# A change to a kernel

A Trainium2 kernel in raw Bass. Each change is traced through the code before it is run; then its result is given, and at the end why.

## The inputs

From the reference program:

~~~python
D_MODEL = 1024
BATCH = 1
SEQ = 512
DEPTH = 1
HEAD_DIM = 64
DSA_HEADS = 8
DIFF_HEADS = 4
DIFF_DIM = 64
IDX_HEADS = 8
IDX_DIM = 64
TOPK_MAX = 256
D_FF = 4 * D_MODEL
ROPE_THETA = 10000.0
EPS = 1e-6
Q_BLOCK = 128
NEG = -1e30
DSA_W = DSA_HEADS * HEAD_DIM
DIFF_W = DIFF_HEADS * 2 * DIFF_DIM
MIX_W = DSA_W + DIFF_W
IN_SIZES = (DSA_W, DSA_W, DSA_W,
            IDX_HEADS * IDX_DIM, IDX_DIM, IDX_HEADS,
            DIFF_W, DIFF_W, DIFF_W)
IN_COLS = int(sum(IN_SIZES))
SPLIT_POINTS = tuple(int(v) for v in np.cumsum(IN_SIZES)[:-1])
f32 = jnp.float32
N_HEADS_ATTN = 8
N_KV_HEADS = 2
HEAD_DIM_ATTN = 64
ATTN_GROUP = N_HEADS_ATTN // N_KV_HEADS
WINDOW = 128
ATTN_BLOCK = WINDOW
N_REL_BUCKETS = 32
REL_MAX_DISTANCE = 128
N_HEADS_MLSTM = 4
HEAD_DIM_MLSTM = 128
MLSTM_CHUNK = 64
CONV_WIDTH = 5
ATTN_Q_W = N_HEADS_ATTN * HEAD_DIM_ATTN
ATTN_KV_W = N_KV_HEADS * HEAD_DIM_ATTN
MLSTM_W = N_HEADS_MLSTM * HEAD_DIM_MLSTM
MLSTM_GATE_W = 2 * 2 * N_HEADS_MLSTM
def setup_inputs(seed=0):
    out = dict(first_inputs(seed))
    for name, value in second_inputs(seed + 1).items():
        if name != "x":
            out[name + "_2"] = value
    return out
def setup_inputs(seed=0):
    import zlib
    import numpy as np
    out = dict(_drawn_inputs(seed))
    spreads = {}
    factors = {'g_post_mix': 2.721,
     'g_pre_mlp': 2.857,
     'g_post_mlp': 2.903,
     'lambda_q1': 8.0,
     'norm1_g_2': 8.0,
     'attn_q_gain_2': 8.0,
     'attn_k_gain_2': 8.0,
     'attn_sink_2': 8.0,
     'rel_bias_table_2': 2.926,
     'mlstm_conv_b_2': 64.0,
     'mlstm_out_gain_2': 8.0,
     'merge_b_2': 8.0,
     'norm2_g_2': 4.714,
     'b_router_group_2': 5.27,
     'b_router_expert_2': 7.163}
    for name, (base, spread) in spreads.items():
        noise = np.random.default_rng([zlib.crc32(name.encode()), seed]).standard_normal(out[name].shape)
        drawn = base * np.exp(spread * noise) if base else spread * noise
        out[name] = __import__('jax').numpy.asarray(drawn.astype(out[name].dtype))
    for name, factor in factors.items():
        out[name] = (out[name] * factor).astype(out[name].dtype)
    return out
~~~

## The kernel

This version passes the check below. Parts that the changes do not touch are left out, as marked.

~~~python
import math
from contextlib import ExitStack
import numpy as np
import concourse.bass as bass
from concourse import mybir
F32 = mybir.dt.float32
I32 = mybir.dt.int32
ALU = mybir.AluOpType
ACT = mybir.ActivationFunctionType
AX = mybir.AxisListType
P = 128
D = 1024
SEQ = 512
NT = SEQ // P
KT = D // P
HD = 64
D_FF = 4 * D
FT = D_FF // P
# ... lines 19 to 37 left out
def build(nc, io, out):
    ctx = ExitStack()
    with ctx:
        def sb(name, shape, dt=F32):
            return ctx.enter_context(nc.sbuf_tensor(name, shape, dt))
        def sem(name):
            return ctx.enter_context(nc.semaphore(name))
        ps = ctx.enter_context(nc.psum_tensor("ps", [P, 8, 512], F32))
# ... lines 46 to 50 left out
        hT = sb("hT", [P, KT, SEQ])
        mix = sb("mix", [P, NT, D])
        yT = sb("yT", [P, KT, SEQ])
        cbuf = sb("cbuf", [P, 8 * 516])
        stage = sb("stage", [P, 2, D])
        smb = sb("smb", [P, 4, 512])
        ptb = sb("ptb", [P, 2, 512])
# ... lines 58 to 72 left out
        ssy, stdy, rsty = col(8), col(8), col(8)
# ... lines 74 to 79 left out
        wi_rows = smb[64:72, 0, :]
        lam_in = cbuf[:, 0:4 * HD].rearrange("p (n d) -> p n d", n=4)
# ... lines 82 to 85 left out
        qaT = R[:, 6656:8704].rearrange("p (c t) -> p c t", c=4)
        kaT = R[:, 8704:10752].rearrange("p (c t) -> p c t", c=4)
# ... lines 88 to 93 stand in the diff
        qkT = R[:, 0:4096].rearrange("p (c t) -> p c t", c=8)
        vext = R[:, 4096:6160].rearrange("p (i h e) -> p i h e", i=NT, h=4)
# ... lines 96 to 102 left out
        convin = cbuf[:, :].rearrange("p (c t) -> p c t", c=8)
        merged = cbuf[:, 0:4096].rearrange("p (c t) -> p c t", c=8)
# ... lines 105 to 193 left out
        C_UP = len(chunks)
        C_DOWN = C_UP + 8
# ... lines 196 to 198 left out
        C_MERGE = C_P2 + len(chunks2)
        C_WO2 = C_MERGE + 6
        def ring_view(c, k, n):
            return ring[c % 2][:, 0:k * n].rearrange("p (k n) -> p k n", k=k)
        def gates_view(c):
            return ring_view(c, KT, 272)[:, :, 256:272]
        def kv_view(c):
            return ring_view(c, KT, 272)[:, :, 0:256]
# ... lines 207 to 209 left out
        small_load = sem("small_load")
        gb_load = sem("gb_load")
# ... lines 212 to 218 stand in the diff
        turn_src, turn_done, turn_evac = sem("turn_src"), sem("turn_done"), sem("turn_evac")
        proj_done = sem("proj_done")
# ... lines 221 to 225 left out
        exp_done, diff_done = sem("exp_done"), sem("diff_done")
        probT_done, pt_ready, pv_done = sem("probT_done"), sem("pt_ready"), sem("pv_done")
# ... lines 228 to 234 stand in the diff
        vext_done, va2_done, sig_done = sem("vext_done"), sem("va2_done"), sem("sig_done")
        sq_done, ssb_done, hstd_done, qkn_done, kdup_done = (
# ... lines 237 to 264 left out
        ov = {n: sem(f"over_{n}") for n in ("wg", "wu", "wd", "id", "gather", "store", "free")}
        y_gather = [[sem(f"y_gather{c}_{i}") for i in range(NT)] for c in range(2)]
# ... lines 267 to 274 left out
        for chunk, dst in ((5, qaT), (6, kaT)):
# ... lines 276 to 281 left out
        C_GATES = b + 4
# ... lines 283 to 311 left out
        for n in range(NT):
            lo, hi = max(0, n - 1), min(NT, n + 2)
# ... lines 314 to 334 left out
        chunk_done = {}
        for g, it_ in enumerate(G1 + G2):
# ... lines 337 to 351 stand in the diff
        @block.sync
        def _(sp):
            for i in range(NT):
                sp.dma_start(x[:, i, :], io["x"][0, i * P:(i + 1) * P, :]).then_inc(x_load[i], 16)
            def load(c, src):
                if c >= 2:
                    sp.wait_ge(*chunk_done[c - 2])
                k, n = src.shape[1], src.shape[2]
                dst = kv_view(c) if c == C_GATES else ring_view(c, k, n)
                sp.dma_start(dst, src).then_inc(ring_load[c % 2], 16)
            def up_cols(at):
                return io["w_up"][0][:, at].rearrange("(k p) c -> p k c", p=P)
            row = 0
            for name, pattern in VECS:
                src = io[name][0].rearrange(pattern, p=P)
                sp.dma_start(vec_rows[row:row + src.shape[0], :], src).then_inc(gain_load, 16)
# ... lines 368 to 374 left out
            def small_in(dst, src):
                smalls.append(dst)
                sp.dma_start(dst, src, allow_slow_non_contiguous=True).then_inc(small_load, 16)
# ... lines 378 to 387 left out
            small_in(br[:, 0:NG], bcast(io["b_router_group_2"][0]))
            small_in(br[:, NG:NG + NE], bcast(io["b_router_expert_2"][0]))
# ... lines 390 to 402 stand in the diff
                     .rearrange("(k p) c -> p k c", p=P))
            for n, src in enumerate(chunks2):
                load(C_P2 + n, src)
                if C_P2 + n == C_GATES:
                    sp.dma_start(gates_view(C_GATES), cols_of(w2, GM, 16)).then_inc(gates_load, 16)
            for half in range(2):
                c = C_MERGE + 3 * half
                load(c, cols_of(w2, MG + 512 * half, 512))
                load(c + 1, cols_of(w2, MG + D + 512 * half, 512))
                c += 2
                sp.wait_ge(*chunk_done[c - 2])
                for j, (name, sm) in enumerate((("w_branch_attn_2", ring_load[c % 2]), ("w_branch_mlstm_2", branch_load))):
                    sp.dma_start(ring[c % 2][:, j * 2048:(j + 1) * 2048].rearrange("p (k n) -> p k n", k=4),
# ... lines 416 to 424 left out
            sp.wait_ge(turn_evac, 40)
            for j in range(3):
                sp.dma_start(views[0][j], source[j][0]).then_inc(loads[j][0], 16)
            slot_free = {c % 2: chunk_done[c] for c in (C_WO2, C_WO2 + 1)}
            first = C_WO2 % 2
            for j in (2, first, 1 - first):
                sp.wait_ge(*(slot_free[j] if j < 2 else (u_done, 8)))
                if j == 1 - first:
                    sp.wait_ge(turn_evac, 48)
                sp.dma_start(views[1][j], source[j][1]).then_inc(loads[j][1], 16)
            with sp.Fori(0, NE // 2 - 1) as it:
                for s in range(2):
                    e = it * 2 + (2 + s)
                    for j, used in enumerate((ex["gub"], ex["gub"], ex["downb"])):
                        sp.wait_ge(used, it * 2 + (s + 1))
                        sp.dma_start(views[s][j], source[j][e]).then_inc(loads[j][s], 16)
            sp.wait_ge(job_ready, 1)
            sp.wait_ge(ex["downb"], NE)
            n = sp.value_load(njobs[0:1, 0:1], min_val=0, max_val=MAXJOBS)
            with sp.If(n > 0):
                with sp.Fori(0, n) as j:
                    which = sp.value_load(jobs[0:1, bass.ds(j, 1)], min_val=0, max_val=NE - 1)
                    sp.wait_ge(ov["free"], j + 1)
                    for q, nm_ in enumerate(("wg", "wu", "wd")):
                        sp.dma_start(views[0][q], source[q][which]).then_inc(ov[nm_], 16)
# ... lines 450 to 454 left out
        def _(pool):
            step = [0]
            def then(ins):
                step[0] += 1
                ins.then_inc(zero_ready, 1)
                pool.wait_ge(zero_ready, step[0])
# ... lines 461 to 538 left out
        def _(pe):
            free_when = {}
            def take(*banks):
                for b in banks:
                    if b in free_when:
                        pe.wait_ge(*free_when.pop(b))
# ... lines 545 to 548 left out
            def turn(n, tiles=range(NT)):
                for i in tiles:
                    src = (mix if n in (T_MIX, T_BR) else None)
                    if n in NORM:
                        pe.wait_ge(turn_src, 4 * NORM[n] + i + 1)
                    elif n == T_MIX:
                        pe.wait_ge(o_evac, 2 * i + 2)
                    else:
                        pe.wait_ge(o_evac, 2 * NT + i + 1)
                        pe.wait_ge(mnorm_done, i + 1)
                    for half in range(2):
                        b = turn_bank(n, i, half)
                        take(b)
                        for k in range(4):
                            f = (4 * half + k) * P
                            t = src[:, i, f:f + P] if src is not None else stage[:, i % 2, f:f + P]
                            ins = pe.transpose(ps[:, b, k * P:(k + 1) * P], t, ident[:, :])
                        ins.then_inc(turn_done, 1)
                        turns[0] += 1
                        free_when[b] = (turn_evac, turns[0])
            chunk_seen = [-1]
            def use_chunk(c):
                if c != chunk_seen[0]:
                    pe.wait_ge(ring_load[c % 2], 16 * (c // 2 + 1))
                    chunk_seen[0] = c
# ... lines 574 to 582 left out
            for g, (kind, c, j, _) in enumerate(G1):
                bank = 4 + g % 4
                use_chunk(c)
                if kind in ("rope", "ki"):
# ... lines 587 to 589 left out
                    wv = ring_view(c, KT, 512 if kind == "rope" else 72)
# ... lines 591 to 593 left out
                elif kind == "val":
                    vals += 1
                    group(bank, val_done, vals)
                    wv = ring_view(c, KT, 512)
# ... lines 598 to 657 left out
            def token_out(c0, nchunk, lhs, when, n, evacs=None):
                for half in range(2):
                    for q in range(nchunk):
                        c = c0 + half * nchunk + q
                        use_chunk(c)
                        for i in range(NT):
                            bank = 2 * i + half
                            if evacs and half == 0 and q == 0:
                                if i == 1:
                                    turn(T_MIX, [3])
                                pe.wait_ge(turn_evac, evacs + 2 * (i + 1))
                            if q == 0:
                                take(bank)
                            for k in range(8):
                                ins = pe.matmul(ps[:, bank, :], lhs(8 * q + k, i), ring_view(c, KT, 512)[:, k, :],
                                                start=(q == 0 and k == 0), stop=(q == nchunk - 1 and k == 7))
                            if q == nchunk - 1:
                                ydone[0] += 1
                                ins.then_inc(y_done, 1)
# ... lines 677 to 716 stand in the diff
                q, = pending
                pending.clear()
# ... lines 719 to 723 left out
            def gate_rows_out():
                pe.wait_ge(gate_rows, 1)
                for q in range(2):
                    take(q)
# ... lines 728 to 740 left out
            for g, (kind, c, j) in enumerate(G2):
# ... lines 742 to 744 left out
                if kind in ("conv", "qnorm", "knorm", "om"):
# ... lines 746 to 754 left out
                    wv = kv_view(c) if kind == "knorm" else ring_view(c, KT, 512)
# ... lines 756 to 758 left out
                elif kind == "vm":
# ... lines 760 to 763 left out
                    pe.wait_ge(turn_evac, 24 + 2 * (j + 1))
# ... lines 765 to 844 left out
            bo = 0
# ... lines 846 to 967 left out
            pe.sem_inc(ov["free"], 1)
            with pe.If(n > 0):
                with pe.Fori(0, n) as j:
# ... lines 971 to 988 left out
                    pe.sem_inc(ov["free"], 1)
        @block.scalar
        def _(act):
            steps = [0]
            def then(ins):
                steps[0] += 1
                ins.then_inc(ac, 1)
                act.wait_ge(ac, steps[0])
            def sumsq(i, src, out_col, done, n_done):
                act.activation(ptb[:, :, :], src, ACT.Square, accum_out=out_col).then_inc(done, 1)
                act.wait_ge(done, n_done)
            def norm(n, i):
# ... lines 1001 to 1003 left out
                else:
                    act.wait_ge(x_ready, {T_MLP: 0, T_N1: 4, T_N2: 12}[n] + i + 1)
                sumsq(i, x[:, i, :].rearrange("p (a b) -> p a b", a=2), ss[:, q:q + 1], sumsq_done, q + 1)
                act.activation(std[:, q:q + 1], ss[:, q:q + 1], ACT.Sqrt, bias=epsc[:, 0:1], scale=1.0 / D
# ... lines 1008 to 1015 stand in the diff
                for a in range(NT + 1):
                    if a < NT:
                        y_norm(e, a)
                    if a >= 1:
                        norm(n, a - 1)
# ... lines 1021 to 1027 left out
            for g, (kind, _, _, dst) in enumerate(G1):
                bank = 4 + g % 4
                if kind in ("rope", "ki"):
# ... lines 1031 to 1040 left out
                    if kind == "ki":
                        act.wait_ge(rope_done, swaps)
                        act.activation(kiT[64:128, :], kiT[0:64, :], ACT.Copy).then_inc(ki_dup, 1)
                elif kind == "val":
                    act.wait_ge(proj_done, g + 1)
                    act.activation(dst, ps[:, bank, :], ACT.Copy).then_inc(val_done, 1)
# ... lines 1047 to 1053 left out
            def attention(us):
# ... lines 1055 to 1065 left out
                def take_turned(un):
# ... lines 1067 to 1070 left out
                    act.activation(ptb[:, u % 2, 0:un["w"]], ps[:, 4 + u % 2, 0:un["w"]], ACT.Copy).then_inc(pt_ready, 1)
                for a in range(len(us) + 6):
# ... lines 1073 to 1076 left out
                    for lag, part in ((4, 0), (5, 1)):
                        if 0 <= a - lag < len(us):
                            un = units[us[a - lag]]
                            if not (un["kind"] == "diff" and un["last"]):
                                continue
                            i = un["tile"]
                            if part == 0:
# ... lines 1084 to 1088 left out
                            else:
                                act.wait_ge(o_ss, i + 1)
                                act.activation(hstd[:, 4 * i:4 * i + 4], hss[:, 4 * i:4 * i + 4], ACT.Sqrt,
# ... lines 1092 to 1105 stand in the diff
                act.activation(qkT[:, c, :], qkT[:, c, :], ACT.Silu, bias=convb[:, c:c + 1]).then_inc(qk_ready, 1)
            def head_std(q):
# ... lines 1108 to 1112 left out
            for g, (kind, _, c) in enumerate(G2):
# ... lines 1114 to 1117 left out
                if kind == "conv":
                    act.activation(convin[:, convs, 2:514], src, ACT.Copy).then_inc(conv_in, 1)
# ... lines 1120 to 1134 left out
                elif kind == "va2":
                    act.wait_ge(gates_raw, c + 1)
                    act.activation(va2[:, 2 * c:2 * c + 2, :], src[:, 0:288].rearrange("p (t n) -> p t n", t=2)[:, :, 0:P],
                                   ACT.Copy).then_inc(va2_done, 1)
# ... lines 1139 to 1147 left out
                    act.activation(kdup[64:128, 0, :], kdup[0:64, 0, :], ACT.Copy).then_inc(kdup_done, 1)
                    act.activation(kdup[0:64, 1, :], kdup[64:128, 1, :], ACT.Copy).then_inc(kdup_done, 1)
# ... lines 1150 to 1157 left out
            for r in range(8):
# ... lines 1159 to 1162 left out
                for j in range(NT):
# ... lines 1164 to 1166 left out
                    lo, hi = ((j + 1) * P, 512) if dr == 0 else (0, j * P)
# ... lines 1168 to 1241 left out
        def _(dve):
            steps = [0]
            def then(ins):
                steps[0] += 1
                ins.then_inc(dv, 1)
                dve.wait_ge(dv, steps[0])
# ... lines 1248 to 1250 left out
            def take_turned(n, i):
                for half in range(2):
# ... lines 1253 to 1256 left out
                    dst = (yT if n == T_BR else hT)[:, 4 * half:4 * half + 4, i * P:(i + 1) * P]
                    if n == T_N2 or (n == T_BR and half == 0):
                        dve.tensor_copy(dst, src).then_inc(turn_evac, 1)
                    elif n == T_BR:
                        then(dve.tensor_tensor(dst, src, bc(gcol[:, 4, 4:8], P), ALU.mult))
                        dve.tensor_tensor(dst, dst, sigT[:, :, i * P:(i + 1) * P], ALU.mult).then_inc(turn_evac, 1)
                    else:
                        gi = {T_PRE: 0, T_MIX: 1, T_MLP: 2, T_N1: 3}[n]
                        dve.tensor_tensor(dst, src, bc(gcol[:, gi, 4 * half:4 * half + 4], P), ALU.mult
                                          ).then_inc(turn_evac, 1)
# ... lines 1267 to 1288 left out
            def add_normed(e, n, i):
                q = 4 * e + i
                dve.wait_ge(ystd, q + 1)
                then(dve.reciprocal(rsty[:, q:q + 1], stdy[:, q:q + 1]))
# ... lines 1293 to 1299 stand in the diff
            dve.wait_ge(const_ready, 1)
            then(dve.memset(epsc[:, :], EPS))
            dve.wait_ge(vecs_done, 1)
            for dst, at, n in ((gcol[:, 0, :], 0, 8), (gcol[:, 2, :], 8, 8), (gcol[:, 3, :], 16, 8), (gcol[:, 4, 4:8], 24, 4),
                               (gcol[:, 5, 0:1], 28, 1), (convb[:, :], 29, 8), (mergeb[:, :], 37, 16)):
                dve.tensor_copy(dst, ps[:, 7, at:at + n])
# ... lines 1306 to 1314 left out
            dve.sem_inc(lam_dot, 1)
# ... lines 1316 to 1330 left out
            for g, (kind, _, _, dst) in enumerate(G1):
                bank = 4 + g % 4
                if kind in ("rope", "ki"):
# ... lines 1334 to 1341 left out
                    dve.tensor_tensor(d_, d_, sw, ALU.add).then_inc(rope_done, 1)
# ... lines 1343 to 1369 left out
            def attention(us):
# ... lines 1371 to 1387 left out
                def difference(un):
# ... lines 1389 to 1395 left out
                    dve.scalar_tensor_tensor(out=a_, in0=b_, scalar=den[:, dc + 1:dc + 2], in1=a_,
                                             op0=ALU.mult, op1=ALU.add).then_inc(diff_done, 1)
# ... lines 1398 to 1408 left out
                def diff_squares(un):
                    i = un["tile"]
                    dve.wait_ge(o_sq, i + 1)
                    dve.tensor_reduce(hss[:, 4 * i:4 * i + 4], stage[:, 0, 0:512].rearrange("p (h e) -> p h e", h=4),
                                      AX.X, ALU.add).then_inc(o_ss, 1)
# ... lines 1414 to 1420 left out
                for a in range(len(us) + 7):
# ... lines 1422 to 1425 left out
                    for lag, kinds, part in ((4, ("topk", "window"), outputs), (5, ("diff",), diff_squares),
                                             (6, ("diff",), diff_outputs)):
                        if 0 <= a - lag < len(us) and units[us[a - lag]]["last"] and units[us[a - lag]]["kind"] in kinds:
                            part(units[us[a - lag]])
# ... lines 1430 to 1432 left out
            def epilog(e, n):
                dve.wait_ge(gb_load, 16 * (e + 1))
                for a in range(NT + 2):
                    if a < NT:
                        add_normed(e, n, a)
                    if 0 <= a - 1 < NT:
# ... lines 1439 to 1451 stand in the diff
                dve.memset(convin[:, :, a:a + 2], 0.0)
# ... lines 1453 to 1455 left out
            dve.tensor_tensor(bline, ps[0:8, 0, :], wmask, ALU.add).then_inc(bline_ready, 1)
# ... lines 1457 to 1471 left out
            for g, (kind, _, c) in enumerate(G2):
                g += len(G1)
                bank = bank2(g)
                if kind == "va2":
                    dve.wait_ge(proj_done, g + 1)
                    gbb = gateb[:, :].unsqueeze(1).broadcast_to([P, 2, 16])
                    dve.tensor_tensor(G[:, 2 * c:2 * c + 2, :], ps[:, bank, 0:288].rearrange("p (t n) -> p t n", t=2)[:, :, P:144],
                                      gbb, ALU.add).then_inc(gates_raw, 1)
# ... lines 1480 to 1493 left out
                elif kind == "conv":
                    dve.wait_ge(conv_in, convs + 1)
                    acc = qkT[:, convs, :]
# ... lines 1497 to 1540 left out
            def weigh(r):
                for j in range(NT):
                    dve.wait_ge(qk_done, 4 * (r // 2) + j + 1)
                    lo, hi = (j * P, 512) if r % 2 == 0 else (0, (j + 1) * P)
                    if j == 0:
                        dve.wait_ge(wexp_done, 7 * (r + 1))
                    dve.scalar_tensor_tensor(out=E[:, r % 2, j, lo:hi], in0=ps[:, j, lo:hi], scalar=DM ** -0.5,
                                             in1=E[:, r % 2, j, lo:hi], op0=ALU.mult, op1=ALU.mult).then_inc(sw_done, 1)
            def head_sum(r):
# ... lines 1550 to 1558 left out
                for b_ in range(2):
                    dst = mix[:, 2 * b_:2 * b_ + 2, at]
                    tmp = stage[:, 0, b_ * 256:(b_ + 1) * 256].rearrange("p (c e) -> p c e", c=2)
# ... lines 1562 to 1579 left out
            for a in range(NT + 1):
                if a < NT:
                    dve.wait_ge(msq_done, a + 1)
                    at = 16 + 4 * a
                    dve.tensor_reduce(hss[:, at:at + 4], stage[:, a % 2, 0:512].rearrange("p (h e) -> p h e", h=4),
                                      AX.X, ALU.add).then_inc(mss_done, 1)
                if a >= 1:
# ... lines 1587 to 1590 left out
                    mv = mix[:, i, 512:1024].rearrange("p (h e) -> p h e", h=4)
                    dve.tensor_tensor(mv, mv, bc(hrs[:, at:at + 4], DM), ALU.mult).then_inc(mnorm_done, 1)
            dve.wait_ge(sig_done, 4)
            for i in range(NT):
                take_turned(T_BR, i)
# ... lines 1596 to 1609 stand in the diff
                add_half(0, i)
# ... lines 1611 to 1619 left out
            then(dve.tensor_scalar(r_place, iot[:, 0:8], -64.0, None, ALU.add))
# ... lines 1621 to 1634 left out
            dve.tensor_tensor(r_gd, gl, bc(r_gm, NG), ALU.subtract).then_inc(r_exp, 1)
# ... lines 1636 to 1641 left out
            dve.tensor_tensor(r_dv, r_v2, r_v1, ALU.subtract).then_inc(r_exp, 1)
# ... lines 1643 to 1647 left out
            dve.tensor_tensor(msel[:, 2, :, :], msel[:, 0, :, :], msel[:, 1, :, :], ALU.add).then_inc(sel_ready, 1)
# ... lines 1649 to 1793 left out
~~~

## The check

Each version is built for the chip and then run in the instruction-level simulator with its race detector on. The run must end, and the outputs must be finite and agree with the reference within bounds. A version can fail by a data race, a semaphore race, a deadlock, NaN or inf, wrong values, a read of memory that it has not written, or a refusal by the build. The simulator fills memory that was never written with NaN and refuses most reads of bytes that still belong to an earlier tile.

## Change 1, to the kernel above

~~~diff
--- before.py
+++ after.py
@@ -88,6 +88,10 @@
         vd = R[:, 10752:12800].rearrange("p (i c) -> p i c", i=NT)
         va = R[:, 12800:14848].rearrange("p (i c) -> p i c", i=NT)
         uT = R[:, 0:FT * 512].rearrange("p (f t) -> p f t", f=FT)
+        w_sum = cbuf[:, 0:4096].rearrange("p (s k c) -> p s k c", s=4, k=4)
+        h_sum = yT[:, :, :].rearrange("p (s a) (h t) -> p s (a h) t", s=4, h=2)
+        u_sum = mix[:, :, :].rearrange("p s (k t) -> p s k t", k=4)
+        y_mlp = yT[:, :, :].rearrange("p (i a) b -> p i a b", a=2)
         idx_s = cbuf[:, 0:1536].rearrange("p (i t) -> p i t", i=3)
         dmask = cbuf[:, 1536:3072].rearrange("p (i t) -> p i t", i=3)
         rbuf = cbuf[:, 3072:4096].rearrange("p (s t) -> p s t", s=2)
@@ -212,7 +216,9 @@
         gain_load, vecs_done, vecs_taken = sem("gain_load"), sem("vecs_done"), sem("vecs_taken")
         ring_load = [sem(f"ring_load{s}") for s in range(2)]
         branch_load, gates_load = sem("branch_load"), sem("gates_load")
-        down_used = sem("down_used")
+        up_prod, up_kept, up_read, u_out = sem("up_prod"), sem("up_kept"), sem("up_read"), sem("u_out")
+        w_sums, t_sums = sem("w_sums"), sem("t_sums")
+        down_prod, down_kept, down_read = sem("down_prod"), sem("down_kept"), sem("down_read")
         dv = sem("dv")
         ac = sem("ac")
         sumsq_done, std_done = sem("sumsq_done"), sem("std_done")
@@ -228,7 +234,6 @@
         o_sq, o_ss, o_std, o_evac = sem("o_sq"), sem("o_ss"), sem("o_std"), sem("o_evac")
         y_done, x_ready = sem("y_done"), sem("x_ready")
         ysumsq, ystd = sem("ysumsq"), sem("ystd")
-        up_done, up_relu, up_free = sem("up_done"), sem("up_relu"), sem("up_free")
         gates_raw, gate_abs, gate_rows = sem("gates_raw"), sem("gate_abs"), sem("gate_rows")
         conv_in, conv_done, qk_ready = sem("conv_in"), sem("conv_done"), sem("qk_ready")
         vone_done = sem("vone_done")
@@ -337,15 +342,25 @@
             chunk_done[it_[1]] = (proj_done, g + 1)
         for half in range(2):
             chunk_done[C_WO + half] = (y_done, 4 * (half + 1))
-            for q in range(4):
-                chunk_done[C_DOWN + 4 * half + q] = ((down_used, 3 * half + q + 1) if q < 3 else
-                                                     (y_done, 8 + 4 * (half + 1)))
             for br_ in range(2):
                 chunk_done[C_MERGE + 3 * half + br_] = (proj_done, len(G1) + len(G2) + 8 * half + 4 * (br_ + 1))
-            chunk_done[C_MERGE + 3 * half + 2] = (y_done, 16 + 4 * (half + 1))
-            chunk_done[C_WO2 + half] = (y_done, 24 + 4 * (half + 1))
+            chunk_done[C_MERGE + 3 * half + 2] = (y_done, 8 + 4 * (half + 1))
+            chunk_done[C_WO2 + half] = (y_done, 16 + 4 * (half + 1))
         for q in range(8):
-            chunk_done[C_UP + q] = (up_done, 4 * (q + 1))
+            chunk_done[C_UP + q] = (up_prod, 7 * (q + 1))
+            chunk_done[C_DOWN + q] = (down_prod, 7 * (q + 1))
+        PRODUCTS = ("P1", "P2", "P5", "P6", "P3", "P7", "P4")
+        READ_BY = dict(P2=1, P6=2, P3=4, P7=5, P5=6, P4=7)
+        def up_bank(c, name):
+            return (4 + 7 * c + PRODUCTS.index(name)) % 8
+        def up_bank_free(c, name):
+            p = PRODUCTS.index(name)
+            if p == 0:
+                return up_read, 7 * (c - 1)
+            if p == 1:
+                return up_kept, c
+            return up_read, 7 * (c - 1) + READ_BY[PRODUCTS[p - 1]]
+        DOWN_BANK = dict(P1=4, P2=5, P5=6, P6=7, P3=0, P7=1, P4=2)
         T_PRE, T_MIX, T_MLP, T_N1, T_BR, T_N2 = range(6)
         NORM = {T_PRE: 0, T_MLP: 1, T_N1: 2, T_N2: 3}
         block = ctx.enter_context(nc.Block())
@@ -390,13 +405,8 @@
             assert len(smalls) == N_SMALL, len(smalls)
             for c in range(2, C_UP):
                 load(c, chunks[c])
-            for n in range(2):
+            for n in range(8):
                 load(C_UP + n, up_cols(slice(n * 512, (n + 1) * 512)))
-            with sp.Fori(0, 3) as it:
-                for s in range(2):
-                    sp.wait_ge(up_done, it * 8 + 4 * (s + 1))
-                    sp.dma_start(ring_view(s, KT, 512), up_cols(bass.ds(it * 1024 + (2 + s) * 512, 512))
-                                 ).then_inc(ring_load[s], 16)
             for n in range(8):
                 half, q = n // 4, n % 4
                 load(C_DOWN + n, io["w_down"][0][q * 1024:(q + 1) * 1024, half * 512:(half + 1) * 512]
@@ -677,40 +687,82 @@
                                 free_when[bank] = when(i, half)
                                 if half == 1 and i >= 2:
                                     turn(n, [i - 2])
-                            elif i == NT - 1:
-                                ins.then_inc(down_used, 1)
             token_out(C_WO, 1, lambda k, i: hT[:, k, i * P:(i + 1) * P], lambda i, half: (x_ready, i + 1), T_MLP, evacs=8)
-            use_chunk(C_UP)
-            pe.wait_ge(turn_evac, 20)
-            for part in range(2):
-                if part == 1:
-                    pe.wait_ge(turn_evac, 24)
-                for j in range(4):
-                    if part == 0:
-                        take(4 + j)
-                    for k in range(KT):
-                        ins = pe.matmul(ps[:, 4 + j, 256 * part:256 * part + 256],
-                                        ring_view(C_UP, KT, 512)[:, k, j * P:(j + 1) * P],
-                                        hT[:, k, 256 * part:256 * part + 256], start=(k == 0), stop=(k == KT - 1))
-                    if part == 0 and j in (0, 2):
-                        turn(T_MLP, [2 + j // 2])
-                    if part == 1:
-                        ins.then_inc(up_done, 1)
-            def up_chunk(s, load, free):
-                pe.wait_ge(ring_load[s], load)
-                for j in range(4):
-                    f = 4 * s + j
-                    pe.wait_ge(up_free, free + (f + 1))
-                    for k in range(KT):
-                        ins = pe.matmul(ps[:, 4 + f % 4, :], ring_view(s, KT, 512)[:, k, j * P:(j + 1) * P],
-                                        hT[:, k, :], start=(k == 0), stop=(k == KT - 1))
-                    ins.then_inc(up_done, 1)
-            up_chunk(1, 16 * ((C_UP + 1) // 2 + 1), 0)
-            with pe.Fori(1, 4) as it:
-                for s in range(2):
-                    up_chunk(s, it * 16 + 16 * ((C_UP + s) // 2 + 1), it * 8)
-            pe.wait_ge(up_free, FT + 4)
-            token_out(C_DOWN, 4, lambda k, i: uT[:, k, i * P:(i + 1) * P], lambda i, half: (x_ready, 4 + i + 1), T_N1)
+            def up_chunk(c):
+                wv = ring_view(C_UP + c, KT, 512)
+                def product(name, lhs, rhs, between=()):
+                    bank = up_bank(c, name)
+                    if bank in free_when:
+                        take(bank)
+                    else:
+                        pe.wait_ge(*up_bank_free(c, name))
+                    for j in range(2):
+                        for k in range(4):
+                            ins = pe.matmul(ps[:, bank, 256 * j:256 * j + 256], lhs[:, k, j * P:(j + 1) * P], rhs[:, k, :],
+                                            start=(j == 0 and k == 0), stop=(j == 1 and k == 3))
+                        if len(between) > j:
+                            turn(T_MLP, [between[j]])
+                    ins.then_inc(up_prod, 1)
+                use_chunk(C_UP + c)
+                if c == 0:
+                    pe.wait_ge(turn_evac, 20)
+                product("P1", wv[:, 0:4, 0:256], hT[:, 0:4, 0:256], (2, 3) if c == 0 else ())
+                product("P2", wv[:, 4:8, 0:256], hT[:, 4:8, 0:256])
+                pe.wait_ge(w_sums, 4 * c + 1)
+                pe.wait_ge(t_sums, 1)
+                product("P5", w_sum[:, 0], h_sum[:, 0])
+                pe.wait_ge(w_sums, 4 * c + 2)
+                pe.wait_ge(t_sums, 2)
+                product("P6", w_sum[:, 1], h_sum[:, 1])
+                pe.wait_ge(w_sums, 4 * c + 3)
+                product("P3", w_sum[:, 3], hT[:, 4:8, 256:512])
+                pe.wait_ge(w_sums, 4 * c + 4)
+                pe.wait_ge(t_sums, 3)
+                product("P7", w_sum[:, 2], h_sum[:, 2])
+                pe.wait_ge(t_sums, 4)
+                product("P4", wv[:, 4:8, 256:512], h_sum[:, 3])
+            for c in range(8):
+                up_chunk(c)
+            def down_chunk(n):
+                half, q = n // 4, n % 4
+                wv = ring_view(C_DOWN + n, KT, 512)
+                lo, hi = slice(8 * q, 8 * q + 4), slice(8 * q + 4, 8 * q + 8)
+                def product(name, lhs, rhs):
+                    bank = DOWN_BANK[name]
+                    if n == 0:
+                        pe.wait_ge(*up_bank_free(8, name))
+                    elif n == 4:
+                        pe.wait_ge(*((down_kept, 1) if name == "P1" else (down_read, READ_BY[name])))
+                    for t in range(2):
+                        for k in range(4):
+                            ins = pe.matmul(ps[:, bank, 256 * t:256 * t + 256], lhs[:, k, t * P:(t + 1) * P], rhs[:, k, :],
+                                            start=(q == 0 and t == 0 and k == 0),
+                                            stop=(q == 3 and t == 1 and k == 3))
+                    ins.then_inc(down_prod, 1)
+                use_chunk(C_DOWN + n)
+                if half == 0:
+                    pe.wait_ge(u_out, 8 * (q + 1))
+                product("P1", uT[:, lo, 0:256], wv[:, 0:4, 0:256])
+                product("P2", uT[:, hi, 0:256], wv[:, 4:8, 0:256])
+                pe.wait_ge(w_sums, 32 + 4 * n + 1)
+                pe.wait_ge(t_sums, 4 + 4 * n + 1)
+                product("P5", u_sum[:, 0], w_sum[:, 0])
+                pe.wait_ge(w_sums, 32 + 4 * n + 2)
+                pe.wait_ge(t_sums, 4 + 4 * n + 2)
+                product("P6", u_sum[:, 1], w_sum[:, 1])
+                pe.wait_ge(t_sums, 4 + 4 * n + 3)
+                product("P3", u_sum[:, 3], wv[:, 4:8, 256:512])
+                pe.wait_ge(w_sums, 32 + 4 * n + 3)
+                pe.wait_ge(t_sums, 4 + 4 * n + 4)
+                product("P7", u_sum[:, 2], w_sum[:, 2])
+                pe.wait_ge(w_sums, 32 + 4 * n + 4)
+                product("P4", uT[:, hi, 256:512], w_sum[:, 3])
+            for n in range(8):
+                down_chunk(n)
+            for name in PRODUCTS:
+                free_when[DOWN_BANK[name]] = (down_kept, 2) if name == "P1" else (down_read, 7 + READ_BY[name])
+            free_when[3] = (up_read, 56)
+            turn(T_N1, [0, 1])
             count = dict(conv=0, vm=0, qn=0, om=0)
             pending = []
             def norm_sums():
@@ -1008,8 +1060,12 @@
                                ).then_inc(std_done, 1)
             def y_norm(e, i):
                 q = 4 * e + i
-                act.wait_ge(y_done, 8 * e + 4 + i + 1)
-                sumsq(i, ps[:, 2 * i:2 * i + 2, :], ssy[:, q:q + 1], ysumsq, q + 1)
+                if e == 0:
+                    act.wait_ge(y_done, 4 + i + 1)
+                    sumsq(i, ps[:, 2 * i:2 * i + 2, :], ssy[:, q:q + 1], ysumsq, q + 1)
+                else:
+                    act.wait_ge(down_read, 11 if i < 2 else 14)
+                    sumsq(i, y_mlp[:, i], ssy[:, q:q + 1], ysumsq, q + 1)
                 act.activation(stdy[:, q:q + 1], ssy[:, q:q + 1], ACT.Sqrt, bias=epsc[:, 0:1], scale=1.0 / D
                                ).then_inc(ystd, 1)
             def y_norm_then(e, n):
@@ -1092,14 +1148,21 @@
                                                bias=epsc[:, 0:1], scale=1.0 / P).then_inc(o_std, 1)
             attention(ALL1)
             y_norm_then(0, T_MLP)
-            with act.Fori(0, 4) as it:
-                for f in range(8):
-                    act.wait_ge(up_done, it * 8 + (f + 1))
-                    act.activation(smb[:, f % 4, :], ps[:, 4 + f % 4, :], ACT.Relu).then_inc(up_relu, 1)
-            act.wait_ge(up_free, FT + 4)
+            def keep(dst, bank, after, n, done):
+                act.wait_ge(after, n)
+                act.activation(dst, ps[:, bank, :], ACT.Copy).then_inc(done, 1)
+            for c in range(8):
+                if c:
+                    act.wait_ge(up_read, 7 * (c - 1) + 2)
+                keep(smb[:, 0, :], up_bank(c, "P1"), up_prod, 7 * c + 1, up_kept)
+            act.wait_ge(up_read, 51)
+            for half in range(2):
+                if half:
+                    act.wait_ge(down_read, 2)
+                keep(smb[:, 0, :], DOWN_BANK["P1"], down_prod, 28 * half + 22, down_kept)
+            y_norm_then(1, T_N1)
             act.dma_start(onehot, io["bucket_onehot"]).then_inc(onehot_load, 16)
             act.dma_start(wmask, io["window_mask"]).then_inc(onehot_load, 16)
-            y_norm_then(1, T_N1)
             convs = qn = 0
             def silu(c):
                 act.wait_ge(conv_done, c + 1)
@@ -1293,7 +1356,8 @@
                 if i >= 2:
                     dve.wait_ge(turn_done, 8 * n + 2 * (i - 2) + 2)
                 st = stage[:, i % 2, :]
-                then(dve.scalar_tensor_tensor(out=st.rearrange("p (a b) -> p a b", a=2), in0=ps[:, 2 * i:2 * i + 2, :],
+                then(dve.scalar_tensor_tensor(out=st.rearrange("p (a b) -> p a b", a=2),
+                                              in0=ps[:, 2 * i:2 * i + 2, :] if e == 0 else y_mlp[:, i],
                                               scalar=rsty[:, q:q + 1], in1=gb[:, :].rearrange("p (a b) -> p a b", a=2),
                                               op0=ALU.mult, op1=ALU.mult))
                 dve.tensor_tensor(x[:, i, :], x[:, i, :], st, ALU.add).then_inc(x_ready, 1)
@@ -1439,13 +1503,150 @@
                         norm_stage(n, a - 1)
                     if 0 <= a - 2:
                         take_turned(n, a - 2)
+            def wide(v):
+                return v.rearrange("p (a b) -> p a b", a=2)
+            def weight_sums_up(c):
+                wv = ring_view(C_UP + c, KT, 512)
+                a11, a12, a21, a22 = (wv[:, 4 * k:4 * k + 4, 256 * n:256 * n + 256] for n in range(2) for k in range(2))
+                dve.wait_ge(ring_load[(C_UP + c) % 2], 16 * ((C_UP + c) // 2 + 1))
+                used = 7 * (c - 1)
+                if c:
+                    dve.wait_ge(up_prod, used + 3)
+                dve.tensor_tensor(w_sum[:, 0], a21, a22, ALU.add).then_inc(w_sums, 1)
+                yield
+                if c:
+                    dve.wait_ge(up_prod, used + 4)
+                dve.wait_ge(w_sums, 4 * c + 1)
+                dve.tensor_tensor(w_sum[:, 1], w_sum[:, 0], a11, ALU.subtract).then_inc(w_sums, 1)
+                yield
+                if c:
+                    dve.wait_ge(up_prod, used + 5)
+                dve.wait_ge(w_sums, 4 * c + 2)
+                dve.tensor_tensor(w_sum[:, 3], a12, w_sum[:, 1], ALU.subtract).then_inc(w_sums, 1)
+                yield
+                if c:
+                    dve.wait_ge(up_prod, used + 6)
+                dve.tensor_tensor(w_sum[:, 2], a11, a21, ALU.subtract).then_inc(w_sums, 1)
+                yield
+            def sums_down(n):
+                half, q = n // 4, n % 4
+                wv = ring_view(C_DOWN + n, KT, 512)
+                b11, b12, b21, b22 = (wv[:, 4 * k:4 * k + 4, 256 * c:256 * c + 256] for k in range(2) for c in range(2))
+                a11, a12, a21, a22 = (uT[:, 8 * q + 4 * k:8 * q + 4 * k + 4, 256 * t:256 * t + 256]
+                                      for t in range(2) for k in range(2))
+                prod, used = (down_prod, 7 * (n - 1)) if n else (up_prod, 49)
+                w0, t0 = 32 + 4 * n, 4 + 4 * n
+                dve.wait_ge(ring_load[(C_DOWN + n) % 2], 16 * ((C_DOWN + n) // 2 + 1))
+                dve.wait_ge(prod, used + 3)
+                dve.tensor_tensor(w_sum[:, 0], b12, b11, ALU.subtract).then_inc(w_sums, 1)
+                dve.wait_ge(u_out, 8 * (q + 1))
+                dve.tensor_tensor(u_sum[:, 0], a21, a22, ALU.add).then_inc(t_sums, 1)
+                yield
+                dve.wait_ge(prod, used + 4)
+                dve.wait_ge(w_sums, w0 + 1)
+                dve.tensor_tensor(w_sum[:, 1], b22, w_sum[:, 0], ALU.subtract).then_inc(w_sums, 1)
+                dve.wait_ge(t_sums, t0 + 1)
+                dve.tensor_tensor(u_sum[:, 1], u_sum[:, 0], a11, ALU.subtract).then_inc(t_sums, 1)
+                yield
+                dve.wait_ge(prod, used + 5)
+                dve.wait_ge(t_sums, t0 + 2)
+                dve.tensor_tensor(u_sum[:, 3], a12, u_sum[:, 1], ALU.subtract).then_inc(t_sums, 1)
+                yield
+                dve.wait_ge(prod, used + 6)
+                dve.tensor_tensor(w_sum[:, 2], b22, b12, ALU.subtract).then_inc(w_sums, 1)
+                dve.tensor_tensor(u_sum[:, 2], a11, a21, ALU.subtract).then_inc(t_sums, 1)
+                yield
+                dve.wait_ge(prod, used + 7)
+                dve.wait_ge(w_sums, w0 + 2)
+                dve.tensor_tensor(w_sum[:, 3], w_sum[:, 1], b21, ALU.subtract).then_inc(w_sums, 1)
+                yield
+            for _ in weight_sums_up(0):
+                pass
             epilog(0, T_MLP)
-            dve.sem_inc(up_free, 4)
-            with dve.Fori(0, 4) as it:
-                for f in range(8):
-                    dve.wait_ge(up_relu, it * 8 + (f + 1))
-                    dve.tensor_tensor(uT[:, bass.ds(it * 8 + f, 1), :], smb[:, f % 4:f % 4 + 1, :],
-                                      smb[:, f % 4:f % 4 + 1, :], ALU.mult).then_inc(up_free, 1)
+            b11, b12, b21, b22 = (hT[:, 4 * k:4 * k + 4, 256 * t:256 * t + 256] for k in range(2) for t in range(2))
+            dve.wait_ge(turn_evac, 24)
+            dve.tensor_tensor(h_sum[:, 0], b12, b11, ALU.subtract).then_inc(t_sums, 1)
+            dve.wait_ge(t_sums, 1)
+            dve.tensor_tensor(h_sum[:, 1], b22, h_sum[:, 0], ALU.subtract).then_inc(t_sums, 1)
+            dve.tensor_tensor(h_sum[:, 2], b22, b12, ALU.subtract).then_inc(t_sums, 1)
+            dve.wait_ge(t_sums, 2)
+            dve.tensor_tensor(h_sum[:, 3], h_sum[:, 1], b21, ALU.subtract).then_inc(t_sums, 1)
+            s1, acc, both, spare = (smb[:, n, :] for n in range(4))
+            def square(f, t, tmp):
+                dve.scalar_tensor_tensor(out=uT[:, f:f + 2, t:t + 256], in0=wide(tmp), scalar=0.0, in1=wide(tmp),
+                                         op0=ALU.max, op1=ALU.mult).then_inc(u_out, 1)
+            for c in range(8):
+                following = weight_sums_up(c + 1) if c < 7 else sums_down(0)
+                bank = {name: ps[:, up_bank(c, name), :] for name in PRODUCTS}
+                read = 7 * c
+                if c:
+                    dve.wait_ge(u_out, 4 * c)
+                dve.wait_ge(up_kept, c + 1)
+                dve.wait_ge(up_prod, read + 2)
+                dve.tensor_tensor(ptb[:, 0, :], s1, bank["P2"], ALU.add).then_inc(up_read, 1)
+                if c < 7:
+                    next(following)
+                dve.wait_ge(up_read, read + 1)
+                square(4 * c, 0, ptb[:, 0, :])
+                dve.wait_ge(up_prod, read + 4)
+                dve.tensor_tensor(acc, s1, bank["P6"], ALU.add).then_inc(up_read, 1)
+                if c < 7:
+                    next(following)
+                dve.wait_ge(up_read, read + 2)
+                dve.tensor_tensor(both, acc, bank["P5"], ALU.add).then_inc(up_read, 1)
+                if c < 7:
+                    next(following)
+                dve.wait_ge(up_prod, read + 5)
+                dve.wait_ge(up_read, read + 3)
+                dve.tensor_tensor(ptb[:, 1, :], both, bank["P3"], ALU.add).then_inc(up_read, 1)
+                dve.wait_ge(up_prod, read + 6)
+                dve.tensor_tensor(acc, acc, bank["P7"], ALU.add).then_inc(up_read, 1)
+                if c < 7:
+                    next(following)
+                dve.wait_ge(up_read, read + 4)
+                square(4 * c, 256, ptb[:, 1, :])
+                dve.wait_ge(up_read, read + 5)
+                dve.tensor_tensor(spare, acc, bank["P5"], ALU.add).then_inc(up_read, 1)
+                dve.wait_ge(u_out, 4 * c + 1)
+                dve.wait_ge(up_prod, read + 7)
+                dve.tensor_tensor(ptb[:, 0, :], acc, bank["P4"], ALU.subtract).then_inc(up_read, 1)
+                dve.wait_ge(up_read, read + 6)
+                square(4 * c + 2, 256, spare)
+                dve.wait_ge(up_read, read + 7)
+                square(4 * c + 2, 0, ptb[:, 0, :])
+                for _ in following:
+                    pass
+            for n in range(8):
+                half, last = n // 4, n % 4 == 3
+                following = sums_down(n + 1) if n < 7 else iter(())
+                read = 7 * half
+                col_ = [y_mlp[:, 2 * t:2 * t + 2, half, 256 * c:256 * c + 256] for t in range(2) for c in range(2)]
+                if last:
+                    dve.wait_ge(down_prod, 7 * n + 2)
+                    dve.wait_ge(down_kept, half + 1)
+                    dve.tensor_tensor(col_[0], wide(s1), wide(ps[:, DOWN_BANK["P2"], :]), ALU.add).then_inc(down_read, 1)
+                next(following, None)
+                if last:
+                    dve.wait_ge(down_prod, 7 * n + 4)
+                    dve.tensor_tensor(acc, s1, ps[:, DOWN_BANK["P6"], :], ALU.add).then_inc(down_read, 1)
+                    dve.wait_ge(down_read, read + 2)
+                    dve.tensor_tensor(both, acc, ps[:, DOWN_BANK["P5"], :], ALU.add).then_inc(down_read, 1)
+                next(following, None)
+                if last:
+                    dve.wait_ge(down_prod, 7 * n + 5)
+                    dve.wait_ge(down_read, read + 3)
+                    dve.tensor_tensor(col_[1], wide(both), wide(ps[:, DOWN_BANK["P3"], :]), ALU.add).then_inc(down_read, 1)
+                next(following, None)
+                if last:
+                    dve.wait_ge(down_prod, 7 * n + 6)
+                    dve.tensor_tensor(acc, acc, ps[:, DOWN_BANK["P7"], :], ALU.add).then_inc(down_read, 1)
+                    dve.wait_ge(down_read, read + 5)
+                    dve.tensor_tensor(col_[3], wide(acc), wide(ps[:, DOWN_BANK["P5"], :]), ALU.add).then_inc(down_read, 1)
+                next(following, None)
+                if last:
+                    dve.wait_ge(down_prod, 7 * n + 7)
+                    dve.tensor_tensor(col_[2], wide(acc), wide(ps[:, DOWN_BANK["P4"], :]), ALU.subtract).then_inc(down_read, 1)
+                next(following, None)
             epilog(1, T_N1)
             dve.memset(vext[:, :, :, DM:DM + 1], 1.0).then_inc(vone_done, 1)
             for a in (0, 514):
@@ -1596,14 +1797,14 @@
             for half in range(2):
                 for j in range(4):
                     bo = 4 * half + j
-                    dve.wait_ge(y_done, 16 + bo + 1)
+                    dve.wait_ge(y_done, 8 + bo + 1)
                     dve.wait_ge(gate_sig, 8 * half + 4 + j + 1)
                     a_, b_ = merged[:, bo, :], stage[:, 0, (j % 2) * 512:(j % 2) * 512 + 512]
                     dve.tensor_tensor(a_, gates[:, 0, j, :], ps[:, (2 * bo) % 4, :], ALU.mult)
                     then(dve.tensor_tensor(b_, gates[:, 1, j, :], ps[:, (2 * bo + 1) % 4, :], ALU.mult))
                     dve.tensor_tensor(a_, a_, b_, ALU.add).then_inc(u_done, 1)
             def add_half(half, i):
-                dve.wait_ge(y_done, 24 + 4 * half + i + 1)
+                dve.wait_ge(y_done, 16 + 4 * half + i + 1)
                 at = x[:, i, half * 512:(half + 1) * 512]
                 dve.tensor_tensor(at, at, ps[:, 2 * i + half, :], ALU.add).then_inc(x_ready, 1)
             for i in range(NT):
~~~

### Trace

1. Hunks in order.
 - Views: `w_sum` on `cbuf`, `h_sum` and `y_mlp` on `yT`, `u_sum` on `mix`.
 - Semaphores: four removed (`down_used`, `up_done`, `up_relu`, `up_free`), nine added.
 - `chunk_done`, `up_bank`, `up_bank_free`, `DOWN_BANK`: new counts; later `y_done` numbers drop by 8.
 - SP: eight plain `load(C_UP + n, ...)` replace the loop.
 - PE: seven products per chunk for up and down, then `turn(T_N1, [0, 1])`.
 - ACT: `y_norm` for e=1 reads `y_mlp`; `keep` copies P1 into `smb[:, 0, :]`; the `onehot` DMAs move after `y_norm_then(1, T_N1)`.
 - DVE: sums, combinations, squares; the merge waits are renumbered.

2. Up algebra. With a = blocks of `wv` (n outer, k inner) and b = blocks of `hT` (k outer, t inner), `w_sum` 0,1,2,3 hold a21+a22, that minus a11, a11-a21, a12 minus slot 1. `h_sum` holds b12-b11, b22 minus that, b22-b12, slot 1 minus b21. P1+P2 = c11. P1+P6 = acc, acc+P5+P3 = c12, acc+P7+P5 = c22, acc+P7-P4 = c21. Expanding gives a Winograd product. The squares land at `4*c` and `4*c + 2`, tokens 0 and 256, in matching places; `max(x,0)*x` is relu squared.

3. Down algebra. The a blocks come from `uT[8q+4k ...]` with t outer, b from `wv` with k outer. P3 pairs `u_sum[:, 3]` with b22, P4 pairs a22 with `w_sum[:, 3]`. `col_` order is (t0,c0),(t0,c1),(t1,c0),(t1,c1), and indices 0,1,3,2 receive c11, c12, c22, c21. Each bank holds token tile times 256 columns, which is what `wide` unfolds.

4. Are the written-bits right with one start per bank? First matmul j=0,k=0 clears the whole bank's bits. The j=1 matmuls find clear bits and overwrite, then add; the Trainium skill's PSUM page states that rule. In the down phase the start is only at q=0,t=0,k=0, and q=1..3 add. No other product shares the bank meanwhile.

5. Up banks. Product number 7c+p uses bank (4+7c+p)%8. The previous user is number 7c+p-8: for p>=1 that is `PRODUCTS[p-1]` of c-1, for p=0 it is P4 of c-2. c=0 uses 4,5,6,7,0,1,2, all in `free_when`. c=1 P1 uses 3, still in `free_when`; c=1 P2 uses 4 and waits `up_kept` 1. c=7 P4 uses 63-8k=... recomputed: (4+55)%8 = 3, freed at `up_read` 56, as `free_when[3]` says. DVE reads run P2=1, P6=2, P5=3, P3=4, P7=5, P5=6, P4=7, equal to `READ_BY`. Down: (60+p)%8 equals `DOWN_BANK`, and `up_bank_free(8, name)` covers it. `turn_bank` is left out. In the old code tile 2 turned after bank 4 held part 0 results, and tile 3 after banks 4..6 did, so neither could use bank 4; P1 at c=0 holds only bank 4.

6. `w_sum` reuse in the up phase. Slot 0 waits product 3 (P5) of c-1, slot 1 product 4 (P6), slot 3 product 5 (P3), slot 2 product 6 (P7). PE waits 4c+1, +2, +3, +4 in the order the DVE writes 0,1,3,2. DVE read-after-write: slot 1 waits 4c+1, slot 3 waits 4c+2. Could slot 1 be overwritten while the older slot 3 sum still reads it? Its wait is `w_sums` 4(c+1)+1, which needs all four earlier increments.

7. `sums_down`: w counts slots 0,1,2,3 and t counts slots 0,1,3,2. PE's P3 waits t+3, P7 waits w+3 and t+4, P4 waits w+4. Reuse waits +3,+4,+5,+6,+7 match P5,P6,P3,P7,P4. n=0 starts from `up_prod` 49, so 52..56, while n=7 has bases w 60 and t 32. Five yields meet five `next` calls, and `weight_sums_up` has four of each.

8. Does a ring slot reload under a DVE read? `chunk_done` fires after P4, and by then PE has waited for all of that chunk's sums. `u_sum` and `uT` reads are ordered the same way.

9. DVE temporaries, c=0. `ptb[:, 0]` written at read 1, squared after wait 1, rewritten after `u_out` 1. `acc` is rewritten with P7 after read 3 finished, and read again after wait 5. `spare` is guarded by `u_out` 4c on the next trip. At c=7, `s1` needs `up_read` 51 before the down copy: 49+2. Half 1 waits `down_read` 2. `acc` at n=7 against the read at 7: PE n=4 P4 waits `down_read` 7 and DVE waits a later `down_prod`. The Trainium skill warns that the DVE drain does not protect same-engine read-after-write; each such pair here has a semaphore wait.

10. Deadlock at the start? `weight_sums_up(0)` runs before `epilog(0)` and waits for chunk C_UP. If the last two of `chunks` are the C_WO ones, its load waits `y_done` 4, the first half of the attention output, which does not need `epilog`. It needs the T_MIX evacuations; their call is in left-out lines, and `epilog` does not issue them. PE's half 1 then waits on DVE, which has moved on. P1 needs `turn_evac` 20 = 8+8+4; `h_sum` waits 24, and PE turns tiles 2 and 3 inside P1 before asking for `t_sums`. No cycle.

11. A middle trip, c=3: PE P1 waits `up_read` 14; DVE finished c=1 there. SP loads C_UP+4 after `up_prod` 21. ACT waits `up_read` 16 and `up_prod` 22. At down n=3, DVE waits `down_prod` 23 and `down_kept` 1, ACT waits 22. At n=4 PE takes banks by `down_kept` 1 and `down_read` 1..7, all issued in n=3.

12. `y_norm(1, i)`: tiles 0,1 need c11 and c12 of half 1, 7+1 and 7+4 = 11. Tiles 2,3 need 14. `ptb` is free by then through `u_out` 32, PE and `down_read`. `y_mlp` overwrites `h_sum` only after `up_prod` 56.

13. Old tenants. `cbuf`'s attention views end before `y_done` 4 as far as printed; `mix` was turned before `turn_evac` 16. Left-out views could add a tenant, but no printed line does. The `onehot` DMA now follows ACT's `x_ready` 8 wait, thus every read of `smb`, `w_sum` and `y_mlp`. ACT's tile norms need only turns of tiles 0 and 1, which PE issues before its left-out lines.

14. Legality: each DVE op has at most one PSUM input, outputs are fp32, each matmul writes 256 columns. `(a h)` merges steps 512 and 256 with h=2, one stride. The merge waits 8+, 16+ follow 8 from C_WO.

15. Weighing. No fault was met. Riskiest is the reuse of `cbuf` before `epilog(0)`, ordered by the `ring_load` wait behind `y_done` 4. Residual risk is unseen tenants and Winograd rounding in fp32 reaching the router choice. The forecast is a pass.

Verdict before the run: it passes the check (chance of passing: 83 in 100).

### Result

The version passed the check. It also gave the right result on a Trainium2 chip.

## Why change 1 passed

A near version failed with a data race:

~~~text
RaceCondition: Single-core race (core 0)
READ(ptb) without proper synchronization with prior op WRITE(ptb) which is DVE instruction #553, but this READ is only synchronized with DVE instructions through #551.
Prior Instruction I-6882 : DVE TensorTensor wait:S[up_read]>=3 out=[dt.float32@ptb_set+512:[[1024, 128], [1, 512]]] in=[dt.float32@smb_set+1024:[[2048, 128], [1, 512]], dt.float32@ps_set:[[4096, 128], [1, 512]]] op=AluOpType.add  update:S[up_read]++1
[cut]
~~~

From that version to this one:

~~~diff
--- before.py
+++ after.py
@@ -1580,4 +1580,6 @@
                 bank = {name: ps[:, up_bank(c, name), :] for name in PRODUCTS}
                 read = 7 * c
+                if c:
+                    dve.wait_ge(u_out, 4 * c)
                 dve.wait_ge(up_kept, c + 1)
                 dve.wait_ge(up_prod, read + 2)
@@ -1602,7 +1604,9 @@
                 if c < 7:
                     next(following)
+                dve.wait_ge(up_read, read + 4)
                 square(4 * c, 256, ptb[:, 1, :])
                 dve.wait_ge(up_read, read + 5)
                 dve.tensor_tensor(spare, acc, bank["P5"], ALU.add).then_inc(up_read, 1)
+                dve.wait_ge(u_out, 4 * c + 1)
                 dve.wait_ge(up_prod, read + 7)
                 dve.tensor_tensor(ptb[:, 0, :], acc, bank["P4"], ALU.subtract).then_inc(up_read, 1)
~~~

The easiest place to break is the chain of DVE temporaries in the up loop. `ptb[:, 1, :]` gets `both` plus P3, and `square(4 * c, 256, ptb[:, 1, :])` reads it on the same engine. The passing version has `dve.wait_ge(up_read, read + 4)` between them. That write is the fourth `up_read` increment of a trip.

The near version lacked that line. Its message names the write: wait `up_read>=3`, output at `ptb_set+512`, input at `smb_set+1024`, which is `both`. So `read` is 0 and c is 0. The reader is not printed, but this square is the only read of `ptb[:, 1, :]` in the up loop. The last `up_read` wait before it was `read + 3`, which covers only `both`, likely #551.

The rule comes from the message: queue order alone does not cover the read. The VectorE page agrees that the drain does not make a same-engine read-after-write safe, but says one intervening DVE op removed the measured staleness. Here the P7 add and a weight sum intervene, so harm on a chip from the near version is unclear (not run).

The same hunk adds `dve.wait_ge(u_out, 4 * c + 1)` before P4's result overwrites `ptb[:, 0, :]`; the wait for `read + 2`, which the later `acc` add increments, already covered the first square's read of it.

The trace in hindsight. The forecast was right. Step 9 decided it: it walks the temporaries and says "each such pair here has a semaphore wait". It lists `ptb[:, 0]`, `acc`, `spare` and `s1`, but never `ptb[:, 1]` with `read + 4`, the pair the near version got wrong. Its general words cover that pair.



Step 5 on `turn_bank`, step 10 on the last two of `chunks`, and step 13 on older tenants of `cbuf` rested on left-out lines. The result settles those doubts for this run, and also the worry about rounding reaching the router.

To carry over. When a change adds a chain of DVE operations through SBUF temporaries, match each read with a wait that covers its own writer, by a count that the writer or a later DVE operation increments, or that another engine increments after waiting for such a count, or with an explicit drain, even on one engine.
